# A change to a kernel

A Trainium2 kernel in raw Bass. Each change is traced through the code before it is run; then its result is given, and at the end why.

## The inputs

From the reference program:

~~~python
D_MODEL = 1024
BATCH = 1
SEQ = 256
DEPTH = 1
CHUNK = 64
N_MEM = 256
SB_HEADS = 8
SB_HEAD_DIM = 64
SB_WIDTH = SB_HEADS * SB_HEAD_DIM
SB_BLOCK = 128
CONV_CH = 256
CONV_WIDTH = 31
SSM_CH = 256
SSM_GROUP = 16
SSM_GROUPS = SSM_CH // SSM_GROUP
SSM_STATE = 64
MIX_WIDTH = SB_WIDTH + CONV_CH + SSM_CH
IN_PROJ = 3 * SB_WIDTH + 2 * CONV_CH + SSM_CH
XA_HEADS = 4
XA_HEAD_DIM = D_MODEL // XA_HEADS
XA_WIDTH = XA_HEADS * XA_HEAD_DIM
FFN_HIDDEN = ((int(math.ceil(8 * D_MODEL / 3)) + 255) // 256) * 256
EPS = 1e-6
CTX_LEN = 256
GRID_W = 64
ML_WIDTH = D_MODEL // 2
ML_HEADS = 4
ML_HEAD_DIM = ML_WIDTH // ML_HEADS
ML_CHUNK = 128
GLA_WIDTH = D_MODEL - ML_WIDTH
GLA_HEADS = 4
GLA_DV = GLA_WIDTH // GLA_HEADS
GLA_KEY_WIDTH = GLA_WIDTH // 2
GLA_DK = GLA_KEY_WIDTH // GLA_HEADS
GLA_RANK = 16
GLA_TAU = 16.0
GLA_CHUNK = 64
CONV_W = 3
MIX_WIDTH_2 = ML_WIDTH + GLA_WIDTH
P_TOTAL = sum(PROJ_WIDTHS)
PEER_HEADS = 8
PEER_NKEYS = 128
PEER_TOPK = 16
PEER_QDIM = 256
def setup_inputs(seed=0):
    out = dict(first_inputs(seed))
    for name, value in second_inputs(seed + 1).items():
        if name != "x":
            out[name + "_2"] = value
    return out
def setup_inputs(seed=0):
    import zlib
    import numpy as np
    out = dict(_drawn_inputs(seed))
    spreads = {}
    factors = {'norm_mix_g': 3.025,
     'sb_q_norm_g': 8.0,
     'sb_k_norm_g': 8.0,
     'conv_dw_b': 2.975,
     'conv_ln_g': 5.95,
     'conv_ln_b': 6.282,
     'ssm_lam_re': 8.0,
     'ssm_b_re': 2.695,
     'ssm_c_re': 2.701,
     'branch_norm_g': 3.648,
     'norm_xa_g': 8.0,
     'norm_mem_g': 8.0,
     'xa_q_norm_g': 8.0,
     'xa_k_norm_g': 8.0,
     'norm_ffn_g': 4.634,
     'ctx_2': 2.835,
     'b_mod_2': 4.27,
     'norm1_g_2': 8.0,
     'ml_norm_g_2': 200.0,
     'gla_lr_w2_2': 2.88,
     'gla_alpha_b_2': 21.824,
     'gla_norm_g_2': 41.558,
     'norm2_g_2': 64.0,
     'norm_f_g_2': 24.328,
     'c_ctx_2': 2.979,
     'ml_conv_w_2': 8.0}
    for name, (base, spread) in spreads.items():
        noise = np.random.default_rng([zlib.crc32(name.encode()), seed]).standard_normal(out[name].shape)
        drawn = base * np.exp(spread * noise) if base else spread * noise
        out[name] = jnp.asarray(drawn.astype(out[name].dtype))
    for name, factor in factors.items():
        out[name] = (out[name] * factor).astype(out[name].dtype)
    return out
~~~

## The kernel

This version passes the check below. Parts that the changes do not touch are left out, as marked.

~~~python
from contextlib import ExitStack
import math
import concourse.bass as bass
from concourse import mybir
ALU = mybir.AluOpType
ACT = mybir.ActivationFunctionType
AX = mybir.AxisListType
F32 = mybir.dt.float32
F32R = mybir.dt.float32r
U32 = mybir.dt.uint32
I32 = mybir.dt.int32
P = 128
D = 1024
KD = D // P
T = 256
# ... lines 16 to 54 left out
        self.number, self.bank, self.takers, self.rank = {}, {}, {}, {}
# ... lines 56 to 58 left out
    def add(self, key, takers, banked=True, upper=0):
# ... lines 60 to 63 left out
        before = None
# ... lines 65 to 90 left out
    return slice(P, T) if (direction, block) == (0, 3) else slice(0, P) if (direction, block) == (1, 2) else slice(0, T)
def program(nc, d):
    plan = Products()
    items, released = [], []
    halves_, halves_released = [], []
    first_items, first_made = [], []
    with ExitStack() as ctx:
        def sb(name, shape, dt=F32):
            t = ctx.enter_context(nc.sbuf_tensor(name, shape, dt))
            return t[tuple(slice(0, n) for n in shape)]
        def sem(name):
            return ctx.enter_context(nc.semaphore(name))
        x = sb("x", [P, KD, T])
        par = sb("par", [P, NPAR])
        ones = sb("ones", [P, P])
        eps = sb("eps", [P, 1])
        eps2 = sb("eps2", [P, 1])
        pick = sb("pick", [P, 8])
        mod = sb("mod", [P, 6, KD, 2])
        gain = sb("gain", [P, 3, KD])
        assert COLS["norm2_g"][0] + 6 == T and COLS["normf_g"][0] >= T
        acts = [par[:, 0:T], sb("acts", [P, T])]
        kept_acts = nc.dram_tensor("kept_acts", (NE, P, T), F32, kind="Internal").ap()
        shapes = {"ring": [P, RING, SLOT], "hh": [P, 2, KD, T], "tables": [P, 2, P], "idx": [P, 3, T]}
        big_parts = {"head": [P, KD * T + 2 * 512 + KD * 32], "hid_low": [P, FB, T], "gates": [P, 4, T],
                     "hid_high": [P, FB, T], "ffn_h": [P, 2, KD, T], "ffn_w": [P, 2, 3, SLOT]}
        big_parts["tail"] = [P, NE * T - sum(math.prod(shape[1:]) for shape in big_parts.values())]
        def views(prefix, dt, shapes):
            with ExitStack() as place:
                handles = {n: place.enter_context(nc.sbuf_tensor(prefix + n, shape, dt)) for n, shape in shapes.items()}
            return {n: t[tuple(slice(0, w) for w in shapes[n])] for n, t in handles.items()}
        whole = views("", F32, {"big": [P, NE * T], **shapes})
        split = views("split_", F32R, {**big_parts, **shapes})
        big, ring = whole["big"], whole["ring"]
        places, at = {}, 0
        for place in sorted(FIRST_HIGH + (XO_LOW, XO_HIGH, MIXED)):
            places[f"gap{at}"], places[place] = [P, place - at], [P, SLOT]
            at = place + SLOT
        first_parts = views("first_", F32R, {str(n): w for n, w in places.items() if w[1]})
        hh = whole["hh"]
        other, h = hh[:, 0], hh[:, 1]
# ... lines 132 to 137 stand in the diff
            at, n = COLS[name]
            assert i < n
            return par[0:parts, at + i:at + i + 1]
        def cols(name):
            at, n = COLS[name]
            return par[:, at:at + n]
        area = Area(big, NE * T)
        sq = area.take(KD, T)
        std = area.take(2, 512)
        weight_sums = std.rearrange("p h (d t) -> p h d t", d=2)
        cond = area.take(KD, 32)
        first = area.at
        lower = area.take(P)
        pair1 = area.take(P)
        qk = area.take(8, T)
        v_sb = area.take(TB, 512)
        u = area.take(2, T)
        glu_e = area.take(2, T)
        pad = area.take(2, CW - 1 + T)
        conv = area.take(2, T)
        cvo = area.take(2, T)
        ssb = area.take(4, NS, 16)
        sm = area.take(24, NS)
        bb = area.take(2, 2, 4, 32)
        bb_t = area.take(2, 2, P)
        bbt = area.take(2, NS, 16)
        cc = area.take(3, NS, 32)
        ramp = area.take(T)
        area.take(-area.at % 16)
        trig_at = area.at
        trig = area.take(2, NS, T)
        bu = area.take(2, NS, T)
        rot = area.take(2, NS, T)
        rot2 = area.take(NS, T)
        ys = area.take(2, T)
        g_e = area.take(2, T)
# ... lines 174 to 194 left out
        hid_low, hid_high = split["hid_low"], split["hid_high"]
        fh_high, fh_low = (split["ffn_h"][:, i] for i in range(2))
        fw_high, fw_low = (split["ffn_w"][:, i] for i in range(2))
# ... lines 198 to 207 left out
        lat_high, lat_low = split["head"][:, 0:KD * T].rearrange("p (k t) -> p k t", k=KD), split["hh"][:, 1]
        ctx_high, ctx_low = split["ring"][:, RING - 1, :].rearrange("p (k t) -> p k t", k=KD), split["hh"][:, 0]
# ... lines 210 to 225 left out
        rows2 = area.take(2, T)[0:36]
# ... lines 227 to 233 left out
        g_rows = area.take(6, 512)[0:36]
# ... lines 235 to 255 left out
        query_in = split["hid_high"].rearrange("p j t -> p (j t)")
# ... lines 257 to 263 left out
        split_slots = split["ring"].rearrange("p s (n w) -> p (s n) w", n=2)
# ... lines 265 to 267 left out
        h_high, h_low = split["hh"][:, 0], split["hh"][:, 1]
# ... lines 269 to 271 left out
        memory_high, memory_low = split["hh"][:, 1], split["hh"][:, 0]
        mixed_high, mixed_low = rounded_at(FIRST_HIGH[4]), rounded_at(MIXED)
        query_sq = big[:, QUERY_SQ:QUERY_SQ + KD * T].rearrange("p (k t) -> p k t", k=KD)
        xq_high, xq_low = split["hh"][:, 1], split["hh"][:, 0]
# ... lines 276 to 280 left out
        std_f = idx[:, 0, :]
        h_std = idx[:, 1, :]
# ... lines 283 to 287 left out
        made = sem("product_made")
# ... lines 289 to 291 left out
        def flag(name):
            if name not in flags:
                flags[name] = sem(name)
            return flags[name]
# ... lines 296 to 303 left out
        def first_tiles(n):
            at = first_items[n]
            high = first_high[n % 3 if n < 14 else 3 + (n - 14) % 3]
            return at, ring[:, at % RING, :], high, split["ring"][:, at % RING, :]
# ... lines 308 to 314 left out
            def link(self, ins):
                self.n += 1
                ins.then_inc(chain[self.name], 1)
                self.eng.wait_ge(chain[self.name], self.n)
# ... lines 319 to 328 left out
            def wait(self, name, n=1):
                self.eng.wait_ge(flag(name), n)
        block = ctx.enter_context(nc.Block())
        @block.tensor
        def _(pe):
# ... lines 334 to 374 left out
            def mm(out, lhsT, rhs, start=True, stop=True):
                return nc.tensor.matmul(out, lhsT, rhs, start=start, stop=stop, skip_group_check=True)
# ... lines 377 to 485 left out
            for i in range(4):
                last = nc.tensor.transpose(bank[:, i * P:(i + 1) * P],
                                           bb[:, i // 2, i % 2, :, :].rearrange("p c h -> p (c h)"), ident[:, :])
# ... lines 489 to 564 left out
            for i in (0, 2, 1, 3):
                bank = begin(("qk_r", i), "dve")
                for j in range(2):
                    for n in range(2):
                        row = 32 * ((2 * i + j) % 4) + 16 * n
                        last = mm(bank[64 * n:64 * n + 64, j * T:(j + 1) * T], ident[:, row:row + 1].to_broadcast([P, 64]),
# ... lines 571 to 613 left out
            def inverses_of_heads(name, at):
                pe.wait_ge(flag(name + "_inverse"), 1)
                for i in range(2):
                    bank = begin((name + "_r", i), "dve")
                    for j in range(2):
                        row = 32 * (2 * i + j)
                        last = mm(bank[:, j * T:(j + 1) * T], ident[:, row:row + 1].to_broadcast([P, P]), std[:, at, 0:T])
# ... lines 621 to 696 left out
            def turn_probs(hd):
                pe.wait_ge(flag("xa_probs_ready"), hd + 1)
                bank = begin(("xpt", hd), "act")
                for m in range(2):
                    for b in range(TB):
                        at = m * T + b * P
                        last = nc.tensor.transpose(bank[:, at:at + P], xp[:, hd % 2, b, m * P:(m + 1) * P], ident[:, :])
# ... lines 704 to 791 left out
                        bank = begin((name, m), "act", upper=upper)
                        three(bank[:, 0:T], w, ctx_high, ctx_low, True)
                    three(bank[:, T:], w, lat_high, lat_low, False).then_inc(made, 1)
                    release_half(w)
            def project_lat(name, i, upper=0):
                bank = begin((name, i), "act", upper=upper)
                ws = [next_half("w2_" + name, i, m) for m in range(2)]
                for m in range(2):
                    last = three(bank[:, m * T:(m + 1) * T], ws[m], lat_high, lat_low, m == 0)
                last.then_inc(made, 1)
                release_half(*ws)
            keys_of("mk", MH)
            for i in range(2):
                project_lat("mq", i)
            after("gates", "act")
            pe.wait_ge(flag("lr_loaded"), 16)
            for i in range(4):
                bank = begin(("alpha", i), "dve")
                mm(bank, lr_w[:, i // 2, (i % 2) * P:(i % 2) * P + P], glr).then_inc(made, 1)
            def values_of(name, b, ws, upper=0):
                bank = begin((name, b), "act", upper=upper)
                high, low = (ctx_high, ctx_low) if b < 2 else (lat_high, lat_low)
                at = slice(b % 2 * P, b % 2 * P + P)
                for k in range(KD):
                    if k % 2 == 0:
                        w_high_, w_low_ = half_split(ws[k // 2], 2)
                    mm(bank, high[:, k, at], w_high_[:, k % 2, :], k == 0, False)
                    mm(bank, high[:, k, at], w_low_[:, k % 2, :], False, False)
                    last = mm(bank, low[:, k, at], w_high_[:, k % 2, :], False, k == KD - 1)
                last.then_inc(made, 1)
            wv = [next_half("w2_mv", i // 2, i % 2) for i in range(4)]
            for b in range(4):
                values_of("mv", b, wv)
            release_half(*wv)
            pe.wait_ge(flag("gate_rows_ready"), 1)
            bank = begin("gcol", "act")
# ... lines 828 to 842 stand in the diff
                        at = (2 * seg + b) * P
                        last = mm(bank[:, b * T:(b + 1) * T], mk_t[:, hd, at:at + P], mq_t[:, hd, :])
                    last.then_inc(made, 1)
            def values(hd):
                for dr in range(2):
                    if dr == 0:
                        pe.wait_ge(flag("scores_ready"), hd + 1)
                    else:
                        after(("ms", hd, 1))
                    bank = begin(("mn", hd, dr), "dve")
                    parts = [(0, 0), (1, 0), (2, 0), (3, P)] if dr == 0 else [(0, 0), (1, 0), (3, 0), (2, 0)]
                    for half in range(2):
                        if half:
                            pe.wait_ge(flag("weights_summed"), 2 * hd + dr + 1)
                            last = mm(bank[:, T:], ones, weight_sums[:, hd % 2, dr, :])
                            continue
                        for n, (b, lo) in enumerate(parts):
                            hi = P if (dr == 1 and b == 2) else T
                            mm(bank[:, lo:hi], mv[:, b, hd * P:(hd + 1) * P], dec[:, hd % 2, dr, b, lo:hi], n == 0, n == 3)
                    last.then_inc(made, 1)
            def gla_keys():
                pe.wait_ge(flag("gla_ready"), 1)
                for i in range(4):
                    bank = begin(("kd", i), "act", upper=1)
                    for b in range(4):
                        last = nc.tensor.transpose(bank[:, b * P:(b + 1) * P], la[:, i, b * P:(b + 1) * P], ident[:, :])
                    last.then_inc(made, 1)
            def gla_scores():
                pe.wait_ge(flag("gla_ready"), 2)
                for j in range(2):
                    bank = begin(("att", j), "act", upper=1)
                    rows_ = slice(64 * j, 64 * j + 64)
                    for c in range(4):
                        for dr in range(2):
                            for hp in range(2):
                                i = 2 * dr + hp
# ... lines 879 to 960 left out
            for i in range(PH):
# ... lines 962 to 986 left out
                if i == 1:
                    after("peer_sum")
                    bank = begin("peer_tokens", "dve")
                    for b in range(TB):
                        last = mm(bank[:, b:b + 1], query_std[:, b * P:(b + 1) * P], ident[:, 0:1])
# ... lines 992 to 1005 left out
            def turn_keys(b):
# ... lines 1007 to 1009 left out
                for i in range(3):
                    last = nc.tensor.transpose(ps[:, 4 + b, i * P:(i + 1) * P], keys3[:, i, b].rearrange("p h k -> p (h k)"),
                                               ident[:, :])
# ... lines 1013 to 1048 left out
            def turn_sums(tb):
                for k in range(KD):
                    if k % 4 == 0:
                        after(("expert_sum", tb, k // 4))
                    last = nc.tensor.transpose(turned[:, tb, k, :], token_sums[:, tb, k * P:(k + 1) * P], ident[:, :])
# ... lines 1054 to 1193 left out
        def _(dve):
# ... lines 1195 to 1199 left out
            def rounded_off(out, f, tmp):
                link(v.tensor_scalar(tmp, f, MAGIC, None, ALU.add))
                link(v.tensor_scalar(tmp, tmp, MAGIC, None, ALU.subtract))
                link(v.tensor_tensor(out, f, tmp, ALU.subtract))
# ... lines 1204 to 1214 left out
            link(v.tensor_scalar(s_k, s_k, MAGIC, None, ALU.subtract))
# ... lines 1216 to 1233 left out
            link(v.tensor_scalar(s_ar, s_ar, 1.0, None, ALU.subtract))
# ... lines 1235 to 1244 left out
            link(v.tensor_tensor(s_fi, s_fi, s_t, ALU.subtract))
# ... lines 1246 to 1252 left out
            link(v.tensor_tensor(bbt[:, 0], bbt[:, 0], bbt[:, 1], ALU.subtract))
# ... lines 1254 to 1276 left out
            for i in range(2):
                v.tensor_tensor(trig[:, i], trig[:, i], rot[:, i], ALU.subtract).then_inc(flag("turns_ready"), 1)
# ... lines 1279 to 1304 left out
            link(v.tensor_tensor(rot[:, 1], rot[:, 1], rot2, ALU.subtract))
# ... lines 1306 to 1311 left out
            for c in range(NS):
                for i in range(2):
                    last = v.tensor_tensor_scan(rot[:, i, c, :], s_mag[:, c:c + 1].to_broadcast([P, T]), rot[:, i, c, :],
# ... lines 1315 to 1318 left out
            link(v.tensor_tensor(bu[:, 0], bu[:, 0], rot2, ALU.subtract))
# ... lines 1320 to 1359 left out
            def exponents(hd):
# ... lines 1361 to 1363 left out
                s.took(("later", hd), v.tensor_tensor(z_w[:, hd % 4, :], z_s[:, hd % 4, :], bank[:, 0:384],
                                                           ALU.subtract))
                s.after(("later", hd))
            def first_low(*ns):
                for n in ns:
                    _, raw_, high, low = first_tiles(n)
                    s.wait("weights_rounded", n + 1)
                    v.tensor_tensor(low, raw_, high.bitcast(F32), ALU.subtract).then_inc(flag("weights_split"), 1)
# ... lines 1372 to 1377 left out
            v.tensor_tensor(memory_low, other, memory_high.bitcast(F32), ALU.subtract).then_inc(flag("memory_split"), 1)
# ... lines 1379 to 1425 left out
            v.tensor_tensor(mixed_low, mixed, mixed_high.bitcast(F32), ALU.subtract).then_inc(flag("mixed_split"), 1)
# ... lines 1427 to 1435 left out
            for k in range(KD):
                s.wait("h_xa", k + 1)
                v.scalar_tensor_tensor(xq_low[:, k, :], x[:, k, :], col("xa_g", k), xq_high[:, k, :].bitcast(F32),
                                       ALU.mult, ALU.subtract).then_inc(flag("h_xa_low"), 1)
# ... lines 1440 to 1453 left out
            def outputs(hd):
# ... lines 1455 to 1457 left out
                s.took(("xo", hd), v.tensor_tensor(xo_low[:, two, :], bank.rearrange("p (a t) -> p a t", a=2),
                                                   xo_high[:, two, :].bitcast(F32), ALU.subtract))
# ... lines 1460 to 1470 left out
            def ffn_low(n):
                q = n % 3
                s.wait("weights_rounded", len(first_items) + n + 1)
                v.tensor_tensor(fw_low[:, q, :], ring[:, (ffn_at + n) % RING, :], fw_high[:, q, :].bitcast(F32),
                                ALU.subtract).then_inc(flag("weights_split"), 1)
# ... lines 1476 to 1494 left out
            v.tensor_tensor(fh_low, h, fh_high.bitcast(F32), ALU.subtract).then_inc(flag("ffn_h_split"), 1)
# ... lines 1496 to 1504 left out
            for i, (scale, which, g_) in enumerate(((1, 0, "norm1_g"), (1, 1, "norm1_g"), (4, 0, "norm2_g"))):
                v.scalar_tensor_tensor(gain[:, i, :], mod[:, scale, :, which], 1.0, cols(g_), ALU.add, ALU.mult)\
                    .then_inc(flag("gain_ready"), 1)
            s.wait("gain_ready", 3)
            def hidden_low(j):
                s.wait("hid_high_ready", j + 1)
                v.tensor_tensor(hid_low[:, j, :], hid[:, j, :], hid_high[:, j, :].bitcast(F32), ALU.subtract)\
# ... lines 1512 to 1526 left out
            def half_low(*ns):
                for n in ns:
                    raw_, high, low = half_tiles(n)
                    s.wait("halves_high", n + 1)
                    v.tensor_tensor(low, raw_, high.bitcast(F32), ALU.subtract).then_inc(flag("halves_split"), 1)
            s.wait("ctx_high_ready")
            v.tensor_tensor(ctx_low, other, ctx_high.bitcast(F32), ALU.subtract).then_inc(flag("ctx_split"), 1)
# ... lines 1534 to 1545 left out
            def lat_remainder(k):
                s.wait("lat_high_ready", k + 1)
                v.scalar_tensor_tensor(lat_low[:, k, :], h[:, k, :], mod[:, 0, k, 0:1], lat_high[:, k, :].bitcast(F32),
                                       ALU.add, ALU.subtract).then_inc(flag("lat_split"), 1)
# ... lines 1550 to 1554 left out
            f_raw, f_log, f_sum, gd, run = (g_rows[:, i] for i in (1, 2, 5, 3, 4))
# ... lines 1556 to 1563 left out
            one = lambda r: ones[r, 0:1].to_broadcast([r.stop - r.start, T])
            def running(dst, src, r, part, backwards, op, initial, by):
                lo, hi = part
                a, b = dst[r, lo:hi], src[r, lo:hi]
                if backwards:
                    a, b = a[:, ::-1], b[:, ::-1]
                return v.tensor_tensor_scan(a, one(r) if by is None else b, b, initial, *op)
            add_, max_ = (ALU.mult, ALU.add), (ALU.max, ALU.max)
            ctx_, lat_ = (0, T), (T, 2 * T)
            running(f_sum, f_raw, fwd, ctx_, True, add_, 0.0, None)
            running(f_sum, f_raw, fwd, lat_, False, add_, 0.0, None)
            running(f_sum, f_raw, bwd, ctx_, False, add_, 0.0, None)
            link(running(f_sum, f_raw, bwd, lat_, True, add_, 0.0, None))
            s.after("gates", "act")
            i_gate = g_rows[:, 0]
            link(v.tensor_tensor(gd[:, 0:T], i_gate[:, 0:T], f_raw[:, 0:T], ALU.subtract))
            link(v.tensor_tensor(gd[:, 0:T], gd[:, 0:T], f_sum[:, 0:T], ALU.add))
            v.tensor_tensor(gd[:, T:], i_gate[:, T:], f_sum[:, T:], ALU.subtract).then_inc(flag("gate_rows_ready"), 1)
            s.wait("gate_rows_ready")
            link(v.tensor_reduce(run[:, 0:1], gd[:, 0:T], AX.X, ALU.max))
            running(run, gd, fwd, lat_, False, max_, run[fwd, 0:1], 1)
            link(running(run, gd, bwd, lat_, True, max_, run[bwd, 0:1], 1))
            m_row = run[:, T:]
            link(v.tensor_tensor(m_row, m_row, f_sum[:, T:], ALU.add))
            link(v.tensor_scalar(m_row, m_row, 0.0, None, ALU.max))
            v.tensor_tensor(rows2[:, 0], f_sum[:, T:], m_row, ALU.subtract).then_inc(flag("m_rows_ready"), 1)
            def short_conv(dst, src, c):
                w0, w1, w2 = (col("conv_w", 8 * j + c) for j in range(3))
                link(v.tensor_scalar(dst, src, w1, None, ALU.mult))
                spans = []
                if dst.shape[1] == 2 * T:
                    spans.append((dst[:, 1:T], src[:, 0:T - 1], dst[:, 0:T - 1], src[:, 1:T]))
                    dst, src = dst[:, T:2 * T], src[:, T:2 * T]
                d4, s4 = (t.rearrange("p (r n) -> p r n", n=64) for t in (dst, src))
                spans.append((d4[:, :, 1:], s4[:, :, :-1], d4[:, :, :-1], s4[:, :, 1:]))
                for d1, s1, _, _ in spans:
                    last = v.scalar_tensor_tensor(d1, s1, w0, d1, ALU.mult, ALU.add)
                link(last)
# ... lines 1602 to 1607 stand in the diff
                last = short_conv(mk_t[:, c, :], mk_raw[:, c, :], 4 + c)
                if c == 0:
                    half_low(8)
                if c == 2:
                    half_low(9)
            last.then_inc(flag("conv2_ready"), 1)
            def convolved_query(c):
                s.after(("mq", c // 2), "act")
                return short_conv(mq_t[:, c, :], mq_raw[:, c, :], c)
            half_low(10)
            convolved_query(0)
            for i in range(4):
                if i == 2:
                    half_low(11)
                bank = s.product(("alpha", i))
                s.took(("alpha", i), v.tensor_scalar(la[:, i, :], bank, col("alpha_b", i), None, ALU.add))
            half_low(12)
            s.after(("alpha", 3))
            v.tensor_scalar(cs, la, -CLIP, None, ALU.max).then_inc(flag("alpha_clipped"), 1)
# ... lines 1627 to 1636 stand in the diff
                    a, b, r = a[:, ::-1], b[:, ::-1], r[:, ::-1]
                last = v.tensor_tensor_scan(a, r, b, 0.0, ALU.mult, ALU.add)
            link(last)
            for dr in range(2):
                c4 = cs[:, 2 * dr:2 * dr + 2, :].rearrange("p i (c n) -> p (i c) n", n=GC)
                end = c4[:, :, 63:64] if dr == 0 else c4[:, :, 0:1]
                v.tensor_tensor(la[:, 2 * dr:2 * dr + 2, :].rearrange("p i (c n) -> p (i c) n", n=GC),
                                end.to_broadcast([P, 16, GC]), c4, ALU.subtract)
                for i in (2 * dr, 2 * dr + 1):
                    lat = cs[:, i, T:].rearrange("p (c n) -> p c n", n=GC)
                    mid = lat[:, :, 32 - dr:33 - dr]
                    last = v.tensor_tensor(q_in[:, i, :].rearrange("p (c n) -> p c n", n=GC), lat,
                                           mid.to_broadcast([P, 4, GC]), ALU.subtract)
            last.then_inc(flag("gla_diffs_ready"), 1)
            half_low(13)
            def decayed_keys():
                s.after(("gk", 1), "act")
                s.wait("gla_exps_ready", 4)
                for dr in range(2):
                    at = slice(2 * dr, 2 * dr + 2)
                    last = v.tensor_tensor(la[:, at, :], la[:, at, :], gk_t, ALU.mult)
                last.then_inc(flag("gla_ready"), 1)
            def decayed_queries():
                s.after(("gq", 0), "act")
                for dr in range(2):
                    at = slice(2 * dr, 2 * dr + 2)
                    v.tensor_tensor(k_in[:, at, :], k_in[:, at, :], gk_t[:, :, T:], ALU.mult)
                    v.tensor_tensor(q_in[:, at, :], q_in[:, at, :], gq_t, ALU.mult)
                    last = v.tensor_tensor(q_st[:, at, :], q_st[:, at, :], gq_t, ALU.mult)
                last.then_inc(flag("gla_ready"), 1)
            def latent_decays(hd):
                for dr in range(2):
                    bank = s.product(("row", hd, dr))
                    s.after(("row", hd, dr), "act")
                    r = 32 * dr + hd
                    for b in (2, 3):
# ... lines 1673 to 1764 left out
            def query_low(n):
                s.wait("weights_rounded", before_queries + n + 1)
                v.tensor_tensor(fw_low[:, n % 3, :], ring[:, (queries_at + n) % RING, :], fw_high[:, n % 3, :].bitcast(F32),
                                ALU.subtract).then_inc(flag("weights_split"), 1)
# ... lines 1769 to 1771 left out
            v.tensor_tensor(query_low_in[:, :, T:], mod[:, 3], query_high_in[:, :, T:].bitcast(F32), ALU.subtract)\
# ... lines 1773 to 1780 left out
            for k in range(KD):
                s.wait("query_in_high", k + 2)
                v.scalar_tensor_tensor(query_low_in[:, k, 0:T], x[:, k, :], gain[:, 2, k:k + 1],
                                       query_high_in[:, k, 0:T].bitcast(F32), ALU.mult, ALU.subtract)\
# ... lines 1785 to 1807 left out
            for k in range(KD):
                s.wait("h_high_ready", k + 1)
                v.scalar_tensor_tensor(h_low[:, k, :], h[:, k, :], mod[:, 3, k, 0:1], h_high[:, k, :].bitcast(F32),
                                       ALU.add, ALU.subtract).then_inc(flag("h_split"), 1)
# ... lines 1812 to 1817 left out
            def low_of(kind, c, q):
                tile, high, low = (u_tile, u_high, u_low) if kind == "u" else (v_tile, v_high, v_low)
                dve.wait_ge(flag(kind + "_high_ready"), c + 1)
                v.tensor_tensor(low[:, q, :], tile[:, q, :], high[q].bitcast(F32), ALU.subtract)\
# ... lines 1822 to 1845 left out
            def best_of_pairs(b):
# ... lines 1847 to 1850 left out
                v.tensor_tensor(keys3[:, 2, b], bv[:, b], bv[:, b, :, 0:1].to_broadcast([P, PH, TOPK]), ALU.subtract)\
# ... lines 1852 to 1882 left out
            def one_hot(n):
                if n >= 4:
                    dve.wait_ge(w_made, n - 3)
                for q in range(4):
                    at = 4 * n + q
                    v.tensor_scalar(hot[n % 4][:, q, 0, :], iota, idx[:, 0, at:at + 1], idx[:, 2, at:at + 1],
                                    ALU.is_equal, ALU.mult)
                last = v.tensor_tensor(hot[n % 4][:, :, 1, :], iota.unsqueeze(1).broadcast_to([P, 4, NE]),
                                       idx[:, 1, 4 * n:4 * n + 4].unsqueeze(2).broadcast_to([P, 4, NE]), ALU.is_equal)
# ... lines 1892 to 1906 left out
            def low_weighted(c, q):
                dve.wait_ge(flag("w_high_ready"), c + 1)
                v.tensor_tensor(w_low[:, q, :], weighted_[:, q, :], w_high[:, q, :].bitcast(F32), ALU.subtract).then_inc(e_ready, 1)
# ... lines 1910 to 1951 left out
        def _(act):
# ... lines 1953 to 1956 left out
            def std_of(key, count, n=T, at=0, added=eps):
                bank = s.product(key)
                s.took(key, a_(std[:, at, 0:n], bank[:, 0:n], ACT.Sqrt, bias=added[:, :], scale=1.0 / count))
            def copy_out(key, dst, src=None, scale=1.0):
                bank = s.product(key)
                s.took(key, a_(dst, bank if src is None else src(bank), ACT.Copy, scale=scale))
# ... lines 1963 to 1965 left out
            a_(sm[:, 0, :], cols("log_dt"), ACT.Exp).then_inc(flag("ssm_dt_ready"), 1)
            s.wait("ssm_a_ready")
            a_(sm[:, 4, :], sm[:, 1, :], ACT.Exp).then_inc(flag("mag_ready"), 1)
# ... lines 1969 to 1979 left out
            for i in (6, 7):
                a_(sm[:, i, :], sm[:, i, :], ACT.Sin, scale=TURN).then_inc(flag("ssm_trig_ready"), 1)
            s.wait("constants_ready", 6)
            for c in range(NS):
                last = a_(trig[:, 1, c, :], ramp, ACT.Copy, scale=sm[:, 5, c:c + 1])
            s.link(last)
            a_(trig[:, 0], trig[:, 1], ACT.Copy, bias=0.25).then_inc(flag("turns_scaled"), 1)
            def mod_row(r):
# ... lines 1988 to 1990 left out
                a_(mod_rows[:, r % 2, :], mod_sum[:, r, :], ACT.Copy).then_inc(flag("mod_rows_ready"), 1)
# ... lines 1992 to 2002 left out
            for i in range(2):
                t = trig[:, i].rearrange("p c t -> p (c t)")
                a_(t, t, ACT.Sin, scale=TURN).then_inc(flag("trig_ready"), 1)
            for b in range(TB):
                copy_out(("v", b), v_sb[:, b, :])
            for i in range(4):
                bank = s.product(("qk", i))
                a_(qk[:, 2 * i:2 * i + 2, :], halves(bank), ACT.Copy)
                s.took(("qk", i), squares(sq[:, 2 * i:2 * i + 2, :], halves(bank)))
            s.after(("qk", 3), "act")
            a_(sm[:, 21, 0:1], sm[:, 0, 0:1], ACT.Copy).then_inc(flag("squares_ready"), 1)
# ... lines 2014 to 2022 left out
            a_(memory_high, other, ACT.Copy).then_inc(flag("memory_split"), 1)
# ... lines 2024 to 2029 left out
            def round_first(*ns):
                for n in ns:
# ... lines 2032 to 2039 left out
                    a_(high, raw_, ACT.Copy).then_inc(flag("weights_rounded"), 1)
# ... lines 2041 to 2044 left out
            def log1p_exp(heads):
                for hd in heads:
                    s.wait("z_clipped", hd + 1)
                    z = z_e[:, hd % 4, :]
                    last = a_(z, z, ACT.Exp)
# ... lines 2050 to 2053 left out
            def exp_weights(hd):
                s.wait("exponents_masked", 2 * (hd + 1))
                w = z_w[:, hd % 4, :]
                a_(w, w, ACT.Exp).then_inc(flag("sb_weights_ready"), 1)
            def heads_out(pair):
                bank = s.product(("o", pair))
                a_(mixed[:, pair, :], bank[:, 0:T], ACT.Copy)
# ... lines 2061 to 2092 left out
            a_(sm[:, 21, 0:1], sm[:, 0, 0:1], ACT.Copy).then_inc(flag("branch_squares_ready"), 1)
# ... lines 2094 to 2098 left out
            for n, part in enumerate((slice(6, 8), slice(4, 6), slice(0, 4))):
                s.wait("mixed_ready", n + 1)
                a_(mixed_high[:, part, :], mixed[:, part, :], ACT.Copy).then_inc(flag("mixed_split"), 1)
# ... lines 2102 to 2106 left out
            for i in range(4):
# ... lines 2108 to 2112 left out
                for k in (2 * i, 2 * i + 1):
                    a_(xq_high[:, k, :], x[:, k, :], ACT.Copy, scale=col("xa_g", k)).then_inc(flag("h_xa"), 1)
            for i in range(4):
                pair = slice(2 * i, 2 * i + 2)
                a_(query_sq[:, pair, :], x[:, pair, :], ACT.Square, scale=(EPS * XD / D) ** 0.5)\
                    .then_inc(flag("xa_sum_squares"), 1)
            round_first(12)
            def heads_raw(key, i, dst):
                bank = s.product((key, i))
                a_(dst[:, 2 * i:2 * i + 2, :], halves(bank), ACT.Copy)
# ... lines 2123 to 2128 left out
            a_(xs[:, 0, 0:1], eps[:, :], ACT.Copy).then_inc(flag("squares_ready"), 1)
            std_of("xq_sum", XD, T, 0, eps2)
            def exps(hd):
# ... lines 2132 to 2135 left out
                for b in range(TB):
                    last = a_(xp[:, hd % 2, b, :], bank[:, b * T:(b + 1) * T], ACT.Exp, bias=xs[:, hd, 2 + b:3 + b],
                              scale=1.0 / 16, accum_out=xs[:, hd, 4 + b:5 + b])
# ... lines 2139 to 2155 left out
            def ffn_high(n):
# ... lines 2157 to 2160 left out
                a_(fw_high[:, n % 3, :], ring[:, at % RING, :], ACT.Copy).then_inc(flag("weights_rounded"), 1)
# ... lines 2162 to 2165 left out
            def scaled_high(i):
                pair = slice(2 * i, 2 * i + 2)
                s.wait("h_ffn", 2 * i + 2)
                a_(fh_high[:, pair, :], h[:, pair, :], ACT.Copy).then_inc(flag("ffn_h_high_ready"), 2)
# ... lines 2170 to 2173 left out
            for j in range(FB):
# ... lines 2175 to 2178 left out
                gate = f_both[:, j % 2, 0, :]
                a_(gate, gate, ACT.Silu).then_inc(flag("silu_ready"), 1)
                s.wait("hid_ready", j + 1)
                a_(hid_high[:, j, :], hid[:, j, :], ACT.Copy).then_inc(flag("hid_high_ready"), 1)
            for n in range(FB + 3, FB + FB // 2):
                ffn_high(n)
            def half_high(*ns):
                for n in ns:
                    raw_, high, _ = half_tiles(n)
                    act.wait_ge(flag(f"half_in_slot{HALF_SLOTS[n % 5]}"), 16 * (n // 5 + 1))
                    a_(high, raw_, ACT.Copy).then_inc(flag("halves_high"), 1)
            s.wait("other_ready", 2)
            act.wait_ge(made, released[max(n for n in range(items.index(None)) if n % RING == RING - 1)])
            a_(ctx_high, other, ACT.Copy).then_inc(flag("ctx_high_ready"), 1)
            half_high(0, 1)
            squares_by_pair("lat_sum", lambda i: s.wait("x_added", i + 1) if i < 3 else
                            s.after(("ffn_out", FB // 2 - 1), "dve"))
            half_high(2)
            act.dma_start(lr_w, d["lr_w"]).then_inc(flag("lr_loaded"), 16)
            std_of("lat_sum", D, T, 0)
            for k in range(KD):
                s.wait("h_lat", k + 1)
                a_(lat_high[:, k, :], h[:, k, :], ACT.Identity, bias=mod[:, 0, k, 0:1]).then_inc(flag("lat_high_ready"), 1)
            half_high(3, 4)
            bank = s.product("gates")
            a_(g_rows[:, 0], bank[0:36, :], ACT.Identity, bias=col("ig_b", 0, 36))
            s.after("gates", "dve")
            copy_out("gates", glr, lambda b: b)
            s.wait("f_clipped")
            s.link(a_(g_rows[:, 2], g_rows[:, 2], ACT.Exp, scale=-1.0))
            a_(g_rows[:, 2], g_rows[:, 2], ACT.Ln, bias=1.0).then_inc(flag("f_log_ready"), 1)
            for c in range(MH):
                copy_out(("mk", c), mk_raw[:, c, :])
                half_high(5 + c)
            copy_out(("mq", 0), mq_raw[:, 0:2, :], halves)
            half_high(9, 10)
# ... lines 2215 to 2221 stand in the diff
            for b in range(2):
                copy_out(("mv", b), mv[:, b, :])
            half_high(13)
            s.wait("conv2_ready", 2)
            a_(mk_t, mk_t, ACT.Silu).then_inc(flag("mkq_ready"), 1)
            a_(mq_t, mq_t, ACT.Silu).then_inc(flag("mkq_ready"), 1)
            for b in range(2, 4):
                copy_out(("mv", b), mv[:, b, :])
            copy_out("gcol", gcol.rearrange("p b r -> p (b r)"), lambda b: b[:, 0:4 * 36])
            s.wait("gla_diffs_ready")
            done = flag("gla_exps_ready")
            a_(k_in, q_in, ACT.Exp, scale=-1.0)
            a_(q_st, cs[:, :, T:], ACT.Exp).then_inc(done, 1)
            a_(q_in, q_in, ACT.Exp).then_inc(done, 1)
            half_high(14)
            a_(la, la, ACT.Exp).then_inc(done, 1)
            ends = cs.rearrange("p (d i) (c n) -> p d i c n", d=2, n=GC)
            for dr in range(2):
                last = a_(e_end[:, 2 * dr:2 * dr + 2, :], ends[:, dr, :, :, 63 if dr == 0 else 0], ACT.Exp)
            last.then_inc(done, 1)
            def exps_of_decays(hd):
                for dr in range(2):
                    bank = s.product(("row", hd, dr))
                    if hd >= 2:
                        s.after(("mn", hd - 2, dr), "dve")
                        if dr:
                            s.wait("ml_heads_ready", hd - 1)
                    a_(floor[:, hd % 2, dr, :], bank[:, T:], ACT.Copy)
                    r = 32 * dr + hd
                    for b in range(2):
                        last = a_(dec[:, hd % 2, dr, b, :], bank[:, 0:T], ACT.Exp, bias=gcol[:, b, r:r + 1])
                    s.took(("row", hd, dr), last)
                for dr in range(2):
                    s.after(("row", hd, dr), "dve")
                    for b in (2, 3):
                        e = dec[:, hd % 2, dr, b, seen_part(dr, b)]
                        last = a_(e, e, ACT.Exp)
# ... lines 2259 to 2268 left out
            copy_out(("gq", 0), gq_t, halves, scale=GC ** -0.5)
# ... lines 2270 to 2280 left out
            for j in range(2):
                bank = s.product(("att", j))
                for odd in range(2):
# ... lines 2284 to 2286 left out
                    last = a_(dst, n, ACT.Copy)
# ... lines 2288 to 2304 left out
            for pair in range(2):
                two = glh[:, 2 * pair:2 * pair + 2, :]
                bank = s.product(("go", pair))
                a_(two, halves(bank), ACT.Copy)
# ... lines 2309 to 2313 left out
            def query_high(n):
# ... lines 2315 to 2318 left out
                a_(fw_high[:, n % 3, :], ring[:, at % RING, :], ACT.Copy).then_inc(flag("weights_rounded"), 1)
# ... lines 2320 to 2322 left out
            a_(query_high_in[:, :, T:], mod[:, 3], ACT.Copy).then_inc(flag("query_in_high"), 1)
            for i in range(4):
                s.after(("mix2_out", i), "dve")
                for k in (2 * i, 2 * i + 1):
                    a_(query_high_in[:, k, 0:T], x[:, k, :], ACT.Copy, scale=gain[:, 2, k:k + 1])\
# ... lines 2328 to 2334 left out
            def high_u(c, q, i, first_=False):
# ... lines 2336 to 2340 left out
                a_(u_high[q], u_tile[:, q, :], ACT.Copy).then_inc(flag("u_high_ready"), 1)
            def high_v(c, q, i, first_=False):
# ... lines 2343 to 2345 left out
                a_(v_high[q], v_tile[:, q, :], ACT.Copy).then_inc(flag("v_high_ready"), 1)
            def high_weighted(c, q, first_=False):
# ... lines 2348 to 2350 left out
                a_(w_high[:, q, :], weighted_[:, q, :], ACT.Copy).then_inc(flag("w_high_ready"), 1)
# ... lines 2352 to 2362 left out
            def exp_weights_of(b):
                s.wait("best_ready", b + 1)
                w3 = keys3[:, 2, b]
                a_(w3, w3, ACT.Exp).then_inc(flag("best_exp_ready"), 1)
            def keep_keys(b):
                copy_out(("keys3", b), idx[:, :, b * P:(b + 1) * P], lambda bk: bk[:, 0:3 * P].rearrange("p (i t) -> p i t", i=3))
            def keep_weights(t, n, half):
                act.wait_ge(w_made, n + 1)
                a_(g_all[:, t:t + 4, :], ps[:, 2 + half, :].rearrange("p (t e) -> p t e", e=NE), ACT.Copy).then_inc(w_read, 1)
# ... lines 2372 to 2384 left out
            for b in range(TB):
                for g in range(4):
                    copy_out(("psc", b, g), psc[:, b, 4 * g:4 * g + 4, :].rearrange("p j e -> p (j e)"),
                             scale=token_inverse[:, b:b + 1])
# ... lines 2389 to 2420 left out
            a_(idx[:, 1, 0:1], eps[:, :], ACT.Sqrt)
# ... lines 2422 to 2434 left out
            def final_std(tb):
                key = ("final_sum", tb)
                s.took(key, a_(std_f[:, tb * P:(tb + 1) * P], s.product(key)[:, 0:P], ACT.Sqrt, bias=eps[:, :],
                               scale=1.0 / D))
# ... lines 2439 to 2444 left out
        def _(pool):
# ... lines 2446 to 2458 left out
            g.memset(pair1[64:P, 64:P], 1.0).then_inc(ready, 1)
            s.wait("constants_ready", 3)
            link(g.memset(ident[:, :], 0.0))
            g.affine_select(ident[:, :], ident[:, :], pattern=[[-1, P]], compare_op=ALU.not_equal, fill=1.0, base=0,
                            channel_multiplier=1).then_inc(ready, 1)
            link(g.memset(lower, 1.0))
            g.affine_select(lower, lower, pattern=[[-1, P]], compare_op=ALU.is_ge, fill=0.0, base=0,
                            channel_multiplier=1).then_inc(ready, 1)
            link(g.memset(pick, 0.0))
            pick4 = pick.rearrange("p (j c) -> p j c", c=2)
            g.affine_select(pick4, pick4, pattern=[[-32, 4], [-1, 2]], compare_op=ALU.not_equal, fill=1.0, base=0,
                            channel_multiplier=1).then_inc(ready, 1)
            s.wait("turns_scaled")
            for i in (1, 0):
                link(g.tensor_scalar(rot[:, i], trig[:, i], 1.0, MAGIC, ALU.mult, ALU.add))
                g.tensor_scalar(rot[:, i], rot[:, i], 1.0, -MAGIC, ALU.mult, ALU.add).then_inc(flag("turns_rounded"), 1)
            def before_query(tile, name, fill=0.0):
                for at in (0, T):
                    t = tile[:, at:at + P]
                    g.affine_select(t, t, pattern=[[1, P]], compare_op=ALU.is_gt, fill=fill, base=0,
                                    channel_multiplier=-1).then_inc(flag(name), 1)
            def mask_softplus(hd):
                s.wait("z_max_ready", hd + 1)
                before_query(z_p[:, hd % 4, :], "softplus_ready")
            def mask_exponents(hd):
                s.after(("later", hd), "dve")
                before_query(z_w[:, hd % 4, :], "exponents_masked", NEVER)
            for first_ in (0, 4):
                for hd in range(first_, first_ + 4):
                    mask_softplus(hd)
                for hd in range(first_, first_ + 4):
                    mask_exponents(hd)
            s.wait("squares_ready", 5)
            for n in (4, 2, 1):
                last = g.tensor_tensor(sq[:, 0:n, :], sq[:, 0:n, :], sq[:, n:2 * n, :], ALU.add)
                if n > 1:
# ... lines 2495 to 2500 stand in the diff
            g.memset(chunks[:, 1, :, GC - 1], 0.0).then_inc(flag("reset_ready"), 1)
            def seen(t, sign, base, n, name):
                g.affine_select(t, t, pattern=[[sign, n]], compare_op=ALU.is_ge, fill=0.0, base=base,
                                channel_multiplier=-sign).then_inc(flag(name), 1)
            for hd in range(MH):
                e = dec[:, hd % 2]
                s.wait("decays_ready", 2 * hd + 1)
                seen(e[:, 0, 2, :], 1, 0, T, "decays_masked")
                seen(e[:, 0, 3, P:T], 1, 0, P, "decays_masked")
                s.wait("decays_ready", 2 * hd + 2)
                seen(e[:, 1, 2, 0:P], -1, 0, P, "decays_masked")
                seen(e[:, 1, 3, :], -1, P, T, "decays_masked")
                if hd >= 2:
                    pool.wait_ge(made, number(("mn", hd - 2, 1)))
                for dr in range(2):
                    if dr == 0:
                        s.wait("scores_ready", hd + 1)
                    else:
                        s.after(("ms", hd, 1), "dve")
                    total_, whole_, half_ = weight_sums[:, hd % 2, dr, :], 2 + dr, slice(P, T) if dr == 0 else slice(0, P)
                    link(g.tensor_tensor(total_, e[:, dr, 0, :], e[:, dr, 1, :], ALU.add))
                    link(g.tensor_tensor(total_, total_, e[:, dr, whole_, :], ALU.add))
                    g.tensor_tensor(total_[:, half_], total_[:, half_], e[:, dr, 5 - whole_, half_], ALU.add)\
                        .then_inc(flag("weights_summed"), 1)
            pool.wait_ge(made, number(("ms", MH - 1, 1)))
            g.memset(att, 0.0).then_inc(flag("att_zeroed"), 1)
            s.wait("att_zeroed")
            pool.wait_ge(made, number(("mn", MH - 2, 1)))
            g.memset(q_z[64:P, 0], 0.0).then_inc(flag("q_zeroed"), 1)
            s.wait("q_zeroed", 1)
            g.memset(q_z[0:64, 1], 0.0).then_inc(flag("q_zeroed"), 1)
            s.wait("q_zeroed", 2)
            for j in range(2):
                s.after(("att", j), "act")
                for dr in range(2):
                    t = att[:, j, dr].rearrange("p b h t -> p (b h) t")
# ... lines 2537 to 2625 left out
~~~

## The check

Each version is built for the chip and then run in the instruction-level simulator with its race detector on. The run must end, and the outputs must be finite and agree with the reference within bounds. A version can fail by a data race, a semaphore race, a deadlock, NaN or inf, wrong values, a read of memory that it has not written, or a refusal by the build. The simulator fills memory that was never written with NaN and refuses most reads of bytes that still belong to an earlier tile.

## Change 1, to the kernel above

~~~diff
--- before.py
+++ after.py
@@ -132,6 +132,7 @@
         tables = whole["tables"]
         ident, iota = tables[:, 0], tables[:, 1]
         idx = whole["idx"]
+        row_parts, pairs = split["idx"][:, 0:2, :].rearrange("p i t -> p (i t)"), split["idx"][:, 2, 0:64]
         ps = ctx.enter_context(nc.psum_tensor("ps", [P, 8, 512], F32))
         sums = ps[:, 4:8, :].rearrange("p b (h t) -> p (b h) t", t=T)
         def col(name, i=0, parts=P):
@@ -828,15 +829,14 @@
             for b in range(4):
                 last = nc.tensor.transpose(bank[:, 36 * b:36 * b + 36], g_rows[:, 3, b * P:(b + 1) * P], ident[0:36, 0:36])
             last.then_inc(made, 1)
-            pe.wait_ge(flag("m_rows_ready"), 2)
+            pe.wait_ge(flag("m_rows_ready"), 3)
             def similarities(hd):
                 if hd == 0:
                     pe.wait_ge(flag("mkq_ready"), 2)
                 for dr in range(2):
                     r = 32 * dr + hd
                     bank = begin(("row", hd, dr), "act", "dve")
-                    mm(bank.rearrange("p (a t) -> p a t", a=2), ident[0:36, r:r + 1].to_broadcast([36, P]),
-                       rows2).then_inc(made, 1)
+                    mm(bank, pairs[0:100, r:r + 1].to_broadcast([100, P]), row_parts[0:100, :]).then_inc(made, 1)
                 for seg in range(2):
                     bank = begin(("ms", hd, seg), "dve")
                     for b in range(2):
@@ -1602,6 +1602,7 @@
                 for _, _, d1, s1 in spans:
                     last = v.scalar_tensor_tensor(d1, s1, w2, d1, ALU.mult, ALU.add)
                 return last
+            v.tensor_tensor(pairs, ident[:, 0:64], ident[:, 64:P], ALU.add)
             half_low(5, 6, 7)
             for c in range(MH):
                 s.after(("mk", c), "act")
@@ -1627,10 +1628,13 @@
             for c in range(1, 4):
                 last = convolved_query(c)
             last.then_inc(flag("conv2_ready"), 1)
+            s.wait("m_rows_ready", 2)
+            v.tensor_tensor(row_parts[64:100, :], rows2.rearrange("p a t -> p (a t)"), row_parts[0:36, :].bitcast(F32),
+                            ALU.subtract).then_inc(flag("m_rows_ready"), 1)
             s.wait("alpha_log_ready")
             link(v.scalar_tensor_tensor(la, cs, -1.0, la, ALU.mult, ALU.min))
             link(v.tensor_scalar(la, la, 1.0 / 16, None, ALU.mult))
-            s.wait("reset_ready", 2)
+            s.wait("reset_ready", 3)
             for i in range(4):
                 a, b, r = cs[:, i, :], la[:, i, :], reset[:, i // 2, :]
                 if i >= 2:
@@ -2215,7 +2219,9 @@
             copy_out(("mq", 1), mq_raw[:, 2:4, :], halves)
             half_high(11, 12)
             s.wait("m_rows_ready")
-            a_(rows2[:, 1], g_rows[:, 4, T:], ACT.Exp, scale=-1.0).then_inc(flag("m_rows_ready"), 1)
+            s.link(a_(rows2[:, 1], g_rows[:, 4, T:], ACT.Exp, scale=-1.0))
+            s.wait("reset_ready")
+            a_(row_parts[0:36, :], rows2.rearrange("p a t -> p (a t)"), ACT.Copy).then_inc(flag("m_rows_ready"), 1)
             s.wait("alpha_clipped")
             s.link(a_(cs, cs, ACT.Exp, scale=-1.0))
             a_(cs, cs, ACT.Ln, bias=1.0).then_inc(flag("alpha_log_ready"), 1)
@@ -2495,6 +2501,7 @@
                     link(last)
             last.then_inc(flag("squares_folded"), 1)
             s.after(("ffn_out", FB // 2 - 1), "dve")
+            g.memset(row_parts.bitcast(F32), 0.0).then_inc(flag("reset_ready"), 1)
             link(g.memset(reset, 1.0))
             chunks = reset.rearrange("p d (c n) -> p d c n", n=GC)
             g.memset(chunks[:, 0, :, 0], 0.0).then_inc(flag("reset_ready"), 1)
~~~

### Trace

1. The hunks in order.
 - Names: `row_parts` is the F32R view of `idx[:, 0:2]`, shape [128, 512]; `pairs` is F32R `idx[:, 2, 0:64]`.
 - PE: `m_rows_ready` wait goes 2 to 3; the ("row", hd, dr) product changes from K = 36 F32 to K = 100 F32R.
 - DVE: `pairs` is written before `half_low(5, 6, 7)`.
 - DVE: wait `m_rows_ready` 2, write `row_parts[64:100]`, increment it; the `reset_ready` wait goes 2 to 3.
 - ACT: the Exp into `rows2[:, 1]` becomes linked, then wait `reset_ready` 1, then Copy into `row_parts[0:36]` with the increment.
 - Pool: memset of `row_parts` to 0 with a `reset_ready` increment, ahead of the `reset` memset.

2. Shapes and algebra. `pairs = ident[:, 0:64] + ident[:, 64:P]` has a one at (p, c) where p = c or p = c + 64. The index is r = 32*dr + hd: first trip 0, hd 1 dr 1 gives 33, last gives 35, all below 64. Column r over rows 0:100 has ones at r and 64 + r; for r = 35 these are 35 and 99, both inside. The product is thus `row_parts[r] + row_parts[64 + r]`, broadcast over 128 output partitions. The 512 columns are a*256 + t, the same order as the old `p (a t)` view. The output is 512 fp32, 2048 bytes, exactly one bank, so the matmul limit holds.

3. Does the split preserve the value? ACT writes the rounded copy into rows 0:36. DVE subtracts that stored value, read through `.bitcast(F32)`, from `rows2`, and writes the remainder into rows 64:100. The weights are 1.0 or 0.0, and one accumulation adds both parts. The remainder may be rounded again, but is already small next to the row. One term therefore recovers nearly all fp32 bits. The old exact row feeds exponent arguments, where this error stays tiny.

4. Could NaN enter through the zero-weight rows? K = 100 reads partitions 36:64 too. Zero times an unwritten NaN would be NaN. Pool's memset covers all 128 partitions and both T halves of `row_parts`, so these rows hold 0.0. Rows 0:36 and 64:100 are overwritten later. `pairs` is written on all 128 partitions. The suspicion is closed by `g.memset(row_parts.bitcast(F32), 0.0)`, provided it is ordered before the reads.

5. Order of those writes. Pool's memset increments `reset_ready` to 1; the two chunk memsets take it to 2 and 3 on the same queue. ACT waits for 1 before its Copy, so the memset cannot erase rows 0:36. DVE waits for `m_rows_ready` 2, which ACT's Copy gives after that wait, so rows 64:100 are also later than the memset. DVE's own increment makes 3, for which PE waits. PE follows DVE, ACT and Pool through that chain.

6. Is `m_rows_ready` met by the wrong increment? DVE writes `rows2[:, 0]` and makes 1. ACT waits for 1, does Exp, links, Copies and makes 2. DVE waits for 2 and makes 3. Each increment is behind the previous value, so no two compete.

7. Does `reset_ready` still guard `reset`? Both chunk writes remain and now mean 2 and 3. DVE waits for 3 before scans using `reset`; the old wait was 2. ACT's wait of 1 can only first be met by the `row_parts` memset, which precedes `link(g.memset(reset, 1.0))`. The link also waits for Pool's reset memset before the chunks.

8. Same-engine reads after writes. ACT Copy reads `rows2[:, 1]`, just written by ACT. The Trainium skill's VectorE page warns that a same-engine read after write needs a semaphore, with the ScalarE case too; `s.link(...)` provides it. The Copy also reads `rows2[:, 0]`, covered by wait 1. DVE reads both after wait 2. The `pairs` write has no increment, but no DVE instruction reads it. It stands long before the DVE subtract in a strict FIFO queue, whose completion increments to 3, and PE waits for that.

9. Is there a cycle? DVE's new wait 2 follows convolved queries 1 to 3, whose last input is ("mq", 1), copied by ACT before this ACT block. ACT needs m_rows 1, issued by DVE before the convolutions, and Pool's first reset increment, which needs only the earlier ffn output. ACT then needs `alpha_clipped`, issued by DVE before the new wait. The alpha products were issued by PE before it waits for 3. DVE formerly waited here for `alpha_log_ready`, which ACT gives still later, so the new wait demands less of ACT. The PE wait for 3 needs nothing that PE issues after it. No cycle.

10. Who else owns `idx`? `std_f` is `idx[:, 0]` and `h_std` is `idx[:, 1]`. Pool waits for the last `("ffn_out", FB // 2 - 1)` on DVE before its memset, and `std_of("lat_sum", ...)` uses `std`, not `idx`. The printed later owners are `keep_keys`, the one-hot code, the `ACT.Sqrt` into `idx[:, 1, 0:1]` and `final_std`, in the later expert stage. The users of `h_std`, and any earlier use of `idx[:, 2]`, are in left-out lines. No printed line shows a conflict between the memset and the row products.

11. Operand rules. The DVE subtract has both SBUF inputs at partition 0 and output at 64, 36 partitions: same input quadrant, so the two-input hazard of the Trainium skill's VectorE page is absent. `pairs` takes both inputs from `ident` at partition 0. Pool touches SBUF only. PE's K = 100 starts at partition 0 for both operands, and both are F32R. A step-0 stationary already occurs with `ident` in F32; for F32R the Trainium skill does not say it is refused.

12. The memset writes through an F32 bitcast of a tensor that an F32R product reads. Would the builder demand a rounded writer? Elsewhere raw data goes through the `whole` handles and rounded data through `split`, which makes the question real. Zero is exact in either format, so values are safe; the Trainium skill does not say how the build treats it. This stays an open risk without a printed line for a refusal.

13. Weighing. Algebra, zero rows, both semaphore counts and progress all close. The riskiest new access is PE's read of `row_parts[36:64]`, closed by Pool's memset through `s.wait("reset_ready")` on ACT and the wait for `m_rows_ready` 3. What remains is the bitcast memset at the build and unseen users of `idx`. The forecast is a pass, with a build refusal as the main alternative.

Verdict before the run: it passes the check (chance of passing: 69 in 100).

### Result

The version passed the check. It also gave the right result on a Trainium2 chip.

## Why change 1 passed

A near version failed with a data race:

~~~text
RaceCondition: Single-core race (core 0)
WRITE(row_parts) without proper synchronization with prior op READ(big) which is PE instruction #2890, but this WRITE is only synchronized with PE instructions through #2865.
Prior Instruction I-3405 :  PE Matmult wait:S[lat_sum_squares]>=1 out=[dt.float32@ps_set:[[4096, 128], [1, 256]]] in=[dt.float32@big_set:[[32768, 128], [1, 256]], dt.float32@ones_set:[[128, 128], [1, 128]]] start_tensor_calc=True stop_tensor_calc=False tile_size=(128, 128) tile_position=(0, 0) 
Current Instruction I-12487 :  PL Memset wait:S[products_taken_by_vector]>=69 out=[dt.float32@row_parts_set:[[512, 128], [1, 512]]] mode=Const constant=0  update:S[reset_ready]++1
~~~

From that version to this one:

~~~diff
--- before.py
+++ after.py
@@ -128,6 +128,4 @@
             at = place + SLOT
         first_parts = views("first_", F32R, {str(n): w for n, w in places.items() if w[1]})
-        row_parts = sb("row_parts", [P, 2 * T], F32R)
-        pairs = sb("pairs", [P, 64], F32R)
         hh = whole["hh"]
         other, h = hh[:, 0], hh[:, 1]
@@ -135,4 +133,5 @@
         ident, iota = tables[:, 0], tables[:, 1]
         idx = whole["idx"]
+        row_parts, pairs = split["idx"][:, 0:2, :].rearrange("p i t -> p (i t)"), split["idx"][:, 2, 0:64]
         ps = ctx.enter_context(nc.psum_tensor("ps", [P, 8, 512], F32))
         sums = ps[:, 4:8, :].rearrange("p b (h t) -> p (b h) t", t=T)
@@ -1604,5 +1603,5 @@
                     last = v.scalar_tensor_tensor(d1, s1, w2, d1, ALU.mult, ALU.add)
                 return last
-            v.tensor_tensor(pairs[:, :], ident[:, 0:64], ident[:, 64:P], ALU.add)
+            v.tensor_tensor(pairs, ident[:, 0:64], ident[:, 64:P], ALU.add)
             half_low(5, 6, 7)
             for c in range(MH):
@@ -2503,5 +2502,5 @@
             last.then_inc(flag("squares_folded"), 1)
             s.after(("ffn_out", FB // 2 - 1), "dve")
-            g.memset(row_parts[:, :].bitcast(F32), 0.0).then_inc(flag("reset_ready"), 1)
+            g.memset(row_parts.bitcast(F32), 0.0).then_inc(flag("reset_ready"), 1)
             link(g.memset(reset, 1.0))
             chunks = reset.rearrange("p d (c n) -> p d c n", n=GC)
~~~

The easiest place to break is the storage for the two new buffers. `views` allocates inside `with ExitStack() as place:`, so the bytes of `big` and `idx` are free again when it returns, though their handles stay in use. A later `sb(...)` can be placed over them. The rule comes from this code together with the message.

The near version called `sb("row_parts", ...)` after those views. The message pairs Pool's `WRITE(row_parts)` with a PE `READ(big)`: 256 columns per partition against `ones`, gated by `lat_sum_squares`, likely `sq` at the start of `big`. Pool's `s.after(("ffn_out", FB // 2 - 1), "dve")` had synchronized it with PE only through #2865, while the read is #2890.

The passing version takes `row_parts, pairs = split["idx"][:, 0:2, :]...`, so the memset lands on `idx` bytes and that read has no common byte with it. The 512 + 64 columns fit `idx`'s 768. Waits are unchanged between the two versions; only the place differs. Within `idx`, memset, ACT copy, DVE remainder and PE read are chained by `reset_ready` 1, then `m_rows_ready` 2 and 3. Later users of `idx` stand partly in left-out lines; the clean run covers them in the simulator. The chip gave the right result too.

The trace in hindsight. The forecast was right. Steps 4 to 6 closed NaN and write order, and step 10 asked who owns `idx`, but no step noticed that `views` frees its bytes, so the danger of a fresh `sb` there was missed. Step 3 is false in "The old exact row feeds exponent arguments": only columns 0:T go to `ACT.Exp`; columns T: are copied to `floor`, already holding an exponential. Step 10 rested on left-out lines for `h_std` and `idx[:, 2]`, and step 12 left the builder's view of the bitcast memset open. The result settles both for this build, along with step 11's doubt about the step-0 F32R operand.

To carry over. When a change adds a buffer beside tensors whose allocation scope has already closed, check which bytes it gets and whether the waits before its first write cover the last readers of those bytes.
